# A change to a kernel

A Trainium2 kernel in raw Bass. Each change is traced through the code before it is run; then its result is given, and at the end why.

## The inputs

From the reference program:

~~~python
D_MODEL = 2048
BATCH = 1
SEQ = 256
DEPTH = 1
ATT_HEADS = 16
ATT_KV_HEADS = 2
HEAD_DIM = 64
ATT_WIDTH = ATT_HEADS * HEAD_DIM
KV_WIDTH = ATT_KV_HEADS * HEAD_DIM
GROUP = ATT_HEADS // ATT_KV_HEADS
WINDOW = 128
BLOCK = 128
ROT_DIM = HEAD_DIM // 4
ROPE_THETA = 500000.0
HG_HEADS = 8
HG_EXPAND = 128
HG_HEAD_V = 128
HG_F_WIDTH = HG_HEADS * HG_EXPAND
HG_V_WIDTH = HG_HEADS * HG_HEAD_V
CHUNK = 64
N_LB = DEPTH + 1
FFN_HIDDEN = ((8 * D_MODEL // 3 + 255) // 256) * 256
N_MOD = 6
IN_COLS = ATT_WIDTH + 2 * KV_WIDTH + 2 * HG_F_WIDTH + 2 * HG_V_WIDTH + 2 * D_MODEL
EPS = 1e-6
PLE_DIM = 256
ATT_HEAD_DIM = 64
ATT_WIDTH_2 = D_MODEL // 2
ATT_HEADS_2 = ATT_WIDTH_2 // ATT_HEAD_DIM
BAND_CHUNKS = 9
MAX_REL_DIST = 256
GLA_HEADS = 4
GLA_WIDTH = D_MODEL // 2
GLA_DV = GLA_WIDTH // GLA_HEADS
GLA_KEY_WIDTH = GLA_WIDTH // 2
GLA_DK = GLA_KEY_WIDTH // GLA_HEADS
GLA_GATE_RANK = 16
GLA_GATE_TAU = 16.0
MIX_WIDTH = ATT_WIDTH_2 + GLA_WIDTH
D_FF = 5632
CONV_WIDTH = 3
def setup_inputs(seed=0):
    out = dict(first_inputs(seed))
    for name, value in second_inputs(seed + 1).items():
        if name != "x":
            out[name + "_2"] = value
    return out
def setup_inputs(seed=0):
    import zlib
    import numpy as np
    out = dict(_drawn_inputs(seed))
    spreads = {}
    factors = {'attn_sinks': 2.68,
     'hg_lower_bounds': 3.502,
     'gla_norm_w_2': 3.563,
     'b_ffn_conv_2': 4.668,
     'norm_ple_w_2': 27.221,
     'att_rel_bias_2': 3.854}
    for name, (base, spread) in spreads.items():
        noise = np.random.default_rng([zlib.crc32(name.encode()), seed]).standard_normal(out[name].shape)
        drawn = base * np.exp(spread * noise) if base else spread * noise
        out[name] = __import__('jax').numpy.asarray(drawn.astype(out[name].dtype))
    for name, factor in factors.items():
        out[name] = (out[name] * factor).astype(out[name].dtype)
    return out
~~~

## The kernel

This version passes the check below. Parts that the changes do not touch are left out, as marked.

~~~python
from contextlib import ExitStack, contextmanager
import numpy as np
import concourse.bass as bass
from concourse import mybir
from concourse.alu_op_type import AluOpType as ALU
ACT = mybir.ActivationFunctionType
AX_X = mybir.AxisListType.X
F32 = mybir.dt.float32
F32R = mybir.dt.float32r
I32 = mybir.dt.int32
P = 128
TOK = 256
TT = TOK // P
D = 2048
KD = D // P
# ... lines 16 to 55 left out
class Phase:
    def __init__(self, plan, iters, groups, mod=None, quarters=False, pair0=0, tight=False):
# ... lines 58 to 116 left out
        plan.fill = [a + iters * b for a, b in zip(plan.fill, per)]
# ... lines 118 to 125 left out
        plan.q = [a + iters * b for a, b in zip(plan.q, self.qper)]
# ... lines 127 to 133 left out
        after = self.split_turn
# ... lines 135 to 162 left out
    def free(self, i, g):
        p = self.pair[g]
        return 1 + self.q0[p] + i * self.qper[p] + self.use[g]
# ... lines 166 to 169 left out
        self.n, self.split, self.fill, self.q, self.mod_units = 0, 0, [0] * 4, [0, 0], 0
# ... lines 171 to 177 left out
        self.up1, self.down1 = [], []
# ... lines 179 to 185 left out
        self.up2, self.down2 = [], []
# ... lines 187 to 305 left out
def build_program(nc, a, out):
    plan = Plan()
    bank0, bank_full0 = bank_bases(plan)
    with ExitStack() as ctx:
        def sb(name, shape, dt=F32):
            return ctx.enter_context(nc.sbuf_tensor(name, shape, dt))
# ... lines 312 to 319 left out
        h_both = sb("h_both", [P, 2, KD, TOK], F32R)
        h_hi, h_lo = h_both[:, 0, :, :], h_both[:, 1, :, :]
# ... lines 322 to 327 left out
        ident = sb("ident", [P, P])
# ... lines 329 to 340 left out
        r_row = sb("r_row", [P, TOK])
# ... lines 342 to 439 left out
        pairs = ctx.enter_context(nc.psum_tensor("psum", [P, 4, COLS], F32))
        psum = [pairs[:, 2 * n:2 * n + 2, :] for n in range(2)]
        bank = ctx.enter_context(nc.psum_tensor("bank", [P, 4, COLS], F32))
# ... lines 443 to 449 left out
        psum_free = [sem("psum_free0"), sem("psum_free1")]
        bank_full = [sem(f"bank_full{n}") for n in range(4)]
        bank_free = [sem(f"bank_free{n}") for n in range(4)]
# ... lines 453 to 465 left out
        def fill(name, b, k=0):
            return 1 + bank0[name][b] + k
# ... lines 468 to 537 left out
        def sum_pe(pe, acc, o, as_rows):
            if as_rows:
                return pe.matmul(o, ones[:], acc, start=True, stop=True, skip_group_check=True)
            for f in range(4):
                part = slice(f * P, (f + 1) * P)
                mm = pe.matmul(o[:, f:f + 1], acc[:, part], ones[:, 0:1], start=(f == 0), stop=(f == 3),
                               skip_group_check=True)
# ... lines 545 to 550 left out
        def mod_pe(pe, ph, i, g, only=None):
            for n, due in enumerate(ph.sums):
                if (due != g) if only is None else n != only:
# ... lines 554 to 558 left out
                pe.wait_ge(bank_free[3], fill(stage, 3, k))
# ... lines 560 to 562 left out
        def mod_dve(dve, ph, i, g, only=None):
            for n, due in enumerate(ph.sums):
                if (due != g) if only is None else n != only:
# ... lines 566 to 595 left out
        def split_w_lo(dve, ph, i, first, last):
            for idx in range(first, last):
                m, slot, _, _, rs, h, full, ncol = ph.half(i, idx)
                for kind, turn, n, number, inc in ph.vector_items(i, idx):
                    if kind == "mod":
                        add_mod(dve, ph, turn, n, number, inc)
                        continue
                    dve.wait_ge(split_hi, m + 1)
                    nc.vector.tensor_tensor(w_lo[:, slot, :, 0:ncol],
                                            raw[:, rs, 2 * h:2 * h + 2, 0:ncol],
                                            w_hi[:, slot, :, 0:ncol].bitcast(F32),
                                            ALU.subtract).then_inc(split_lo, inc)
        def span(ph, g, final=False, part=None):
            first = (ph.end[g - 1] if g else 0) + 4
            last = ph.end[g] + 4
            if part is not None:
# ... lines 612 to 615 left out
        def products(pe, ph, i, g, hi, lo, k_first=0, transposed=False, ready=None,
# ... lines 617 to 620 left out
            if part[0] == 0:
                pe.wait_ge(psum_free[ph.pair[g]], ph.free(i, g))
            for idx in range(start + part[0], start + part[1]):
# ... lines 624 to 627 left out
                if ready:
                    tile_ready(pe, ready, (k_first + ph.halves[idx][3]) // 2)
                for kk in range(2):
# ... lines 631 to 634 left out
                    if not transposed:
                        for t in range(TT):
                            o = ps[:, t, 0:ncol]
                            xh, xl = hi[:, k, t * P:(t + 1) * P], lo[:, k, t * P:(t + 1) * P]
                            pe.matmul(o, xh, wh[:, 0:ncol], start=first, stop=False,
                                      skip_group_check=True)
                            pe.matmul(o, xh, wl[:, 0:ncol], start=False, stop=False,
                                      skip_group_check=True)
                            mm = pe.matmul(o, xl, wh[:, 0:ncol], start=False, stop=last,
                                           skip_group_check=True)
                    else:
                        for f in range(-(-ncol // P)):
# ... lines 647 to 649 left out
                            pe.matmul(o, fh, hi[:, k, :], start=first and f % 2 == 0, stop=False,
                                      skip_group_check=True)
                            pe.matmul(o, fh, lo[:, k, :], start=False, stop=False,
                                      skip_group_check=True)
                            mm = pe.matmul(o, fl, hi[:, k, :], start=False, stop=last,
                                           skip_group_check=True)
                mm.then_inc(w_used, inc)
        x_t = tokbuf[:].rearrange("p t d -> p (t d)").rearrange("p (k t) -> p k t", t=TOK)
        def first_products(pe, q, g):
            ph = plan.first
            for h in range(2):
# ... lines 661 to 664 left out
                for kk in range(2):
# ... lines 666 to 668 left out
                    if g < 3:
                        for t in range(TT):
                            o = psum[g][:, t, :] if g < 2 else bank[:, 1, t * ncol:(t + 1) * ncol]
                            xh, xl = h_hi[:, k, t * P:(t + 1) * P], h_lo[:, k, t * P:(t + 1) * P]
                            pe.matmul(o, xh, wh[:, 0:ncol], start=begin and (g < 2 or t == 0), stop=False,
                                      skip_group_check=True)
                            pe.matmul(o, xh, wl[:, 0:ncol], start=False, stop=False,
                                      skip_group_check=True)
                            mm = pe.matmul(o, xl, wh[:, 0:ncol], start=False, stop=end,
                                           skip_group_check=True)
                    else:
                        for f in range(4):
                            o = bank[:, 2 + f // 2, (f % 2) * TOK:(f % 2 + 1) * TOK]
                            fh, fl = wh[:, f * P:(f + 1) * P], wl[:, f * P:(f + 1) * P]
                            pe.matmul(o, fh, h_hi[:, k, :], start=begin and f % 2 == 0, stop=False,
                                      skip_group_check=True)
                            pe.matmul(o, fh, h_lo[:, k, :], start=False, stop=False,
                                      skip_group_check=True)
                            mm = pe.matmul(o, fl, h_hi[:, k, :], start=False, stop=end,
                                           skip_group_check=True)
                mm.then_inc(w_used, inc)
        def ada_sum_pe(pe, q):
            pe.wait_ge(sem("ada_used"), 4 + 8 * (q + 1))
            pe.wait_ge(bank_free[0], fill("ada", 0, q))
            for n in range(8):
                mm = pe.matmul(bank[:, 0, n:n + 1], ada_acc[:, q % 2, n // 4, (n % 4) * P:(n % 4 + 1) * P],
                               ones[:, 0:1], start=(n == 0), stop=(n == 7), skip_group_check=True)
# ... lines 696 to 715 left out
        def first_h_dve(dve, chain, q):
# ... lines 717 to 738 left out
            for h in range(2):
# ... lines 740 to 742 left out
                nc.vector.tensor_tensor(h_lo[:, k:k + 2, :], tmp[:, h], h_hi[:, k:k + 2, :].bitcast(F32),
                                        ALU.subtract).then_inc(sem("first_lo"), 1)
        def first_h_act(act, q):
            for h in range(2):
                k = 4 * q + 2 * h
                act.wait_ge(sem("first_scaled"), 2 * q + h + 1)
                nc.scalar.activation(h_hi[:, k:k + 2, :], tmp[:, h], ACT.Copy).then_inc(sem("first_hi"), 1)
# ... lines 750 to 752 left out
        def proj_products(pe, n):
            ph = plan.proj[n]
            for idx in range(len(ph.halves)):
# ... lines 756 to 758 left out
                if c == 0:
                    pe.wait_ge(psum_free[ph.pair[j]], ph.free(0, j))
                for k in range(2):
                    wh, wl = w_hi[:, slot, k, 0:COLS // 2], w_lo[:, slot, k, 0:COLS // 2]
                    for t in range(TT):
                        o = psum[ph.pair[j]][:, t, c * COLS // 2:(c + 1) * COLS // 2]
                        xh, xl = p_hi[:, k, t * P:(t + 1) * P], p_lo[:, k, t * P:(t + 1) * P]
                        pe.matmul(o, xh, wh, start=k == 0 and c == 0, stop=False, skip_group_check=True)
                        pe.matmul(o, xh, wl, start=False, stop=False, skip_group_check=True)
                        mm = pe.matmul(o, xl, wh, start=False, stop=k == 1 and c == 1, skip_group_check=True)
# ... lines 769 to 772 left out
        def transpose_pair_pe(pe, stage, src, b, r=None, first=0):
            pe.wait_ge(bank_free[b % 4], fill(stage, b % 4, b // 4))
            for k in range(2):
                for t in range(TT):
                    o = bank[:, b % 4, (2 * k + t) * P:(2 * k + t + 1) * P]
                    tile = src[:, t, (first + 2 * b + k) * P:(first + 2 * b + k + 1) * P]
                    if r is None:
                        mm = pe.transpose(o, tile, ident[:])
                    else:
                        mm = pe.matmul(o, tile, diag[:, t, :], start=(k == 0 and t == 0),
                                       stop=(k == 1 and t == 1), skip_group_check=True)
            mm.then_inc(bank_full[b % 4], 1)
        def r_row_pe(pe, stage, b, r):
            pe.wait_ge(sem("rms"), r + 1)
            pe.wait_ge(bank_free[b], fill(stage, b))
            for t in range(TT):
                mm = pe.matmul(bank[:, b, t * P:(t + 1) * P], stats[:, r, 2 + t:3 + t].to_broadcast([P, P]),
                               ident[:], start=t == 0, stop=t == TT - 1, skip_group_check=True)
            mm.then_inc(bank_full[b], 1)
        def keep_busy(pe, ready, n):
            pe.wait_ge(*ready)
            for k in range(n):
                pe.matmul(bank[:, 3, :].rearrange("p (s t) -> p s t", s=2), h_hi[:, k % KD, 0:P],
                          h_both[:, :, k % KD, :], start=True, stop=True, skip_group_check=True)
        def up_products(pe, ph, i, g, stage, ready=None, part=(0, 8)):
            region = pairs if g == 0 else bank
            if part[0] == 0:
                if g == 0 and ready:
                    for n in range(2):
                        pe.wait_ge(psum_free[n], ph.free(i, n))
                if g:
                    for b in range(4):
                        pe.wait_ge(bank_free[b], fill(stage, b, i))
            start, stop = (ph.end[g - 1] if g else 0), ph.end[g]
            def half(idx, fs):
                _, slot, inc, m, *_ = ph.half(i, idx)
                pe.wait_ge(split_lo, 8 + m + 1)
                for kk in range(2):
                    k = ph.halves[idx][3] + kk
                    first = idx == start and kk == 0
                    last = idx == stop - 1 and kk == 1
                    for f in fs:
                        cols_ = slice(f * P, (f + 1) * P)
                        pe.matmul(region[:, f, :].rearrange("p (s t) -> p s t", s=2),
                                  w_hi[:, slot, kk, cols_], h_both[:, :, k, :], start=first, stop=False,
                                  skip_group_check=True)
                        mm = pe.matmul(region[:, f, TOK:], w_lo[:, slot, kk, cols_], h_both[:, 0, k, :],
                                       start=False, stop=last, skip_group_check=True)
                if 3 in fs:
                    mm.then_inc(w_used, inc)
            if g == 0 and not ready:
                for fs in ((0, 1), (2, 3)):
                    pe.wait_ge(psum_free[fs[0] // 2], ph.free(i, fs[0] // 2))
# ... lines 826 to 828 left out
            for idx in range(start + part[0], start + part[1]):
                if ready:
                    tile_ready(pe, ready, ph.halves[idx][3] // 2)
                half(idx, range(4))
        def normed_products(pe, ph, stage, r, transposed=False, up=None):
            for b in range(4):
                transpose_pair_pe(pe, stage, x, b, r)
            for h in range(KD // 2):
                if up:
                    up_products(pe, ph, 0, 0, up, ready=stage, part=(h, h + 1))
                else:
                    products(pe, ph, 0, 0, h_hi, h_lo, transposed=transposed, ready=stage, part=(h, h + 1))
                if h < 4:
                    transpose_pair_pe(pe, stage, x, 4 + h, r)
        def split_act(act, stage, hi, tiles, gain=None, shift=None, between=None, ahead=4):
            for b in range(tiles // 2):
                if between and b > ahead:
                    split_w_hi(act, between, 0, b - 1, b)
                if shift is not None:
# ... lines 848 to 852 left out
                if gain is None:
# ... lines 854 to 862 left out
            if between:
                split_w_hi(act, between, 0, 7, 8)
        def gained_pair_act(act, stage, b, gain):
            act.wait_ge(bank_full[b % 4], filled(stage, b % 4, b // 4))
            for k in range(2):
                f = 2 * b + k
                nc.scalar.activation(h_hi[:, f, :], bank[:, b % 4, k * TOK:(k + 1) * TOK], ACT.Identity,
                                     scale=gain[:, f:f + 1]).then_inc(sem(f"{stage}_hi"), 1)
        def gained_pair_dve(dve, stage, b, gain):
            dve.wait_ge(sem(f"{stage}_hi"), 2 * b + 2)
            for k in range(2):
                f = 2 * b + k
                ins = nc.vector.scalar_tensor_tensor(
                    h_lo[:, f, :], bank[:, b % 4, k * TOK:(k + 1) * TOK], gain[:, f:f + 1],
                    h_hi[:, f, :].bitcast(F32), ALU.mult, ALU.subtract)
            ins.then_inc(bank_free[b % 4], 1)
        def split_dve(dve, stage, hi, lo, tiles, gain=None, shift=None, row=None, between=None, ahead=4):
# ... lines 880 to 884 left out
            if shift is not None or row is not None:
                for b in range(tiles // 2):
# ... lines 887 to 889 left out
                    for k in range(2):
                        f = 2 * b + k
                        tile_ = bank[:, b % 4, k * TOK:(k + 1) * TOK]
                        if row is None:
                            ins = nc.vector.tensor_scalar(tmp[:, b % 2, k, :], tile_, gain[:, f:f + 1],
                                                          shift[:, f:f + 1], ALU.mult, ALU.add)
                        else:
                            ins = nc.vector.scalar_tensor_tensor(tmp[:, b % 2, k, :], tile_, gain[:, f:f + 1],
                                                                 row[:], ALU.mult, ALU.mult)
# ... lines 899 to 901 left out
                    if between and b > ahead:
                        split_w_lo(dve, between, 0, b - 1, b)
                lower(tiles // 2 - 1)
                if between:
                    split_w_lo(dve, between, 0, 7, 8)
                return
            for b in range(tiles // 2):
                if between and b > ahead:
                    split_w_lo(dve, between, 0, b - 1, b)
                if gain is None:
# ... lines 912 to 924 left out
            if between:
                split_w_lo(dve, between, 0, 7, 8)
# ... lines 927 to 942 left out
        def normed_dve(dve, r):
            dve.wait_ge(sem("rms"), r + 1)
            for t in range(TT):
                nc.vector.tensor_scalar(diag[:, t, :], ident[:], stats[:, r, 2 + t:3 + t], None,
# ... lines 947 to 988 left out
        def scores_pe(pe, r, b, q, k, k_tile):
            for hh in range(4):
# ... lines 991 to 994 left out
                pe.wait_ge(bank_free[hh], fill(f"attn{r}_s{b}", hh))
                pe.matmul(o[:, 0:P], q[rows_, h // 2, 0:P], kk[:, 0:P], start=True, stop=False,
                          skip_group_check=True)
                mm = pe.matmul(o[:, P:3 * P], q[rows_, h // 2, P:2 * P], kk, start=False, stop=True,
                               skip_group_check=True)
                mm.then_inc(bank_full[hh], 1)
        def toep_back(h, n):
            row = toep[:, h, 0:n]
            return bass.AP(tensor=row.tensor, offset=row.offset + n - 1, ap=[row.ap[0], [-1, n]])
# ... lines 1004 to 1034 left out
        def turn_pe(pe, r, b, s):
            pe.wait_ge(sem(f"attn{r}_exp"), EXPS[r] * (b + 1))
            for hh in range(4):
                pe.wait_ge(bank_free[hh], fill(f"attn{r}_t{b}", hh))
                for n in range(3):
                    mm = pe.transpose(bank[:, hh, n * P:(n + 1) * P], s[:, hh, n * P:(n + 1) * P],
                                      ident[:])
# ... lines 1042 to 1049 left out
        def values_pe(pe, r, b, p_, v):
            for hh in range(4):
                pe.wait_ge(bank_free[hh], emptied(f"attn{r}_t{b}", hh))
            pe.wait_ge(bank_free[0], fill(f"attn{r}_v{b}", 0))
# ... lines 1054 to 1081 left out
        def recurrence_keys_pe(pe, r, ready):
            heads, dv, q, k, kt, sc, v, st, _ = REC[r]
            per_bank = COLS // dv
            pe.wait_ge(sem(f"rec{r}_k_ready"), ready)
            for b in range(2 * heads // 4):
                o = KEY_BANK[r] + b
                pe.wait_ge(bank_free[o], fill(f"rec{r}_k", o))
# ... lines 1089 to 1093 left out
        def recurrence_updates_pe(pe, r, chunks):
# ... lines 1095 to 1098 left out
            for c in chunks:
                t, ps = chunk_place(c)
                for n in range(2):
                    b = 2 * (c % 2) + n
                    pe.wait_ge(bank_free[b], fill(f"rec{r}_u{c}", b))
# ... lines 1104 to 1109 left out
        def recurrence_outputs_pe(pe, r):
            heads, dv, q, k, kt, sc, v, st, _ = REC[r]
            per_bank = COLS // dv
            for b in range(4):
                pe.wait_ge(bank_free[b], fill(f"rec{r}_o", b))
# ... lines 1115 to 1218 left out
        def gain_of(name):
            return cols[:, ROW[name]:ROW[name] + KD]
# ... lines 1221 to 1314 left out
        def _(act):
# ... lines 1316 to 1365 left out
            for g in range(4, len(ph.groups)):
                for s, part in enumerate(parts(ph, g)):
# ... lines 1368 to 1384 left out
                    if part[1] == ph.end[g] - (ph.end[g - 1] if g else 0):
                        act.wait_ge(w_used, ph.done(0, g))
                        ps, free = psum[ph.pair[g]], psum_free[ph.pair[g]]
                        if g < 5:
                            nc.scalar.activation(qs[:, 4 * (g - 3):4 * (g - 2), :].rearrange("p h t -> p (h t)"),
                                                 ps[:].rearrange("p b c -> p (b c)"), ACT.Silu
                                                 ).then_inc(free, 1)
                        elif g < 7:
                            nc.scalar.activation(logf[:, 4 * (g - 5):4 * (g - 4), :].rearrange("p h t -> p (h t)"),
                                                 ps[:].rearrange("p b c -> p (b c)"), ACT.Sigmoid
                                                 ).then_inc(free, 1)
                        elif g < 9:
                            nc.scalar.activation(vh[:, :, (g - 7) * COLS:(g - 6) * COLS], ps[:], ACT.Copy
                                                 ).then_inc(free, 1)
                        elif g < 11:
                            nc.scalar.activation(
                                tokbuf[:, :, D // 2 + (g - 9) * COLS:D // 2 + (g - 8) * COLS],
                                ps[:], ACT.Sigmoid).then_inc(free, 1)
                        elif g < 19 and g % 2:
                            if g > 11:
                                act.wait_ge(psum_free[ph.pair[g - 1]], ph.freed(0, g - 1))
                            nc.scalar.activation(sig_a[:], ps[:], ACT.Sigmoid).then_inc(free, 1)
                        elif g < 27 and g % 2:
                            if g > 19:
                                act.wait_ge(psum_free[ph.pair[g - 1]], ph.freed(0, g - 1))
                            nc.scalar.activation(sig_b[:], ps[:], ACT.Sigmoid).then_inc(free, 1)
# ... lines 1411 to 1455 left out
                act.wait_ge(sem("norm1_scaled"), b + 1)
# ... lines 1457 to 1459 left out
                                         bias=mod_cols[:, 3 * KD + f:3 * KD + f + 1]).then_inc(sem("norm1_hi"), 1)
            split_w_hi(act, plan.up1[0], 0, 7, 8)
            for part, (g0, n) in enumerate(FFN_PARTS):
                ph = plan.up1[part]
                def up1_act(i, begun=0):
# ... lines 1465 to 1467 left out
                    nc.scalar.activation(act_g[:], pairs[:, :, TOK:], ACT.Copy).then_inc(sem("gate_low"), 1)
# ... lines 1469 to 1507 left out
            for g in range(len(ph.groups)):
                for s, part in enumerate(parts(ph, g)):
# ... lines 1510 to 1531 left out
                    if g in (4, 5, 9, 10, 11, 12) and s == 2:
                        act.wait_ge(w_used, ph.done(0, g))
                        ps, free = psum[ph.pair[g]], psum_free[ph.pair[g]]
# ... lines 1535 to 1545 left out
                        ins.then_inc(free, 1)
# ... lines 1547 to 1685 left out
        def _(dve):
# ... lines 1687 to 1776 left out
            for g in range(4, len(ph.groups)):
                for s, part in enumerate(parts(ph, g)):
# ... lines 1779 to 1843 left out
                    if at == (19, 0):
                        split_dve(dve, "heads0", rec_hi, rec_lo, HG_W // P)
# ... lines 1846 to 1849 left out
                    if at == (26, 0):
                        split_dve(dve, "merged_a", h_hi, h_lo, 8)
                    if at == (26, 1):
                        split_dve(dve, "merged_b", h_hi[:, 8:, :], h_lo[:, 8:, :], 4)
                    if at == (27, 0):
                        split_dve(dve, "merged_c", h_hi[:, 12:, :], h_lo[:, 12:, :], 4)
# ... lines 1856 to 1878 left out
            split_w_lo(dve, plan.up1[0], 0, 3, 4)
            dve.wait_ge(bank_full[3], filled("r_row1", 3))
            nc.vector.tensor_copy(r_row[:], bank[:, 3, 0:TOK]).then_inc(bank_free[3], 1)
            dve.wait_ge(bank_free[3], emptied("r_row1", 3))
            def lower1(b):
                dve.wait_ge(sem("norm1_hi"), 2 * b + 2)
                for k in range(2):
                    f = 2 * b + k
                    ins = nc.vector.scalar_tensor_tensor(
                        h_lo[:, f, :], tmp[:, b % 2, k, :], mod_cols[:, 3 * KD + f:3 * KD + f + 1],
                        h_hi[:, f, :].bitcast(F32), ALU.add, ALU.subtract)
                ins.then_inc(bank_free[b % 4], 1)
            for b in range(KD // 2):
# ... lines 1892 to 1894 left out
                for k in range(2):
                    f = 2 * b + k
                    ins = nc.vector.scalar_tensor_tensor(
                        tmp[:, b % 2, k, :], bank[:, b % 4, k * TOK:(k + 1) * TOK], a_cols[:, 1, f:f + 1], r_row[:],
                        ALU.mult, ALU.mult)
                ins.then_inc(sem("norm1_scaled"), 1)
                if b:
                    lower1(b - 1)
                if b > 4:
                    split_w_lo(dve, plan.up1[0], 0, b - 1, b)
            lower1(KD // 2 - 1)
            split_w_lo(dve, plan.up1[0], 0, 7, 8)
            for part, (g0, n) in enumerate(FFN_PARTS):
                ph = plan.up1[part]
                def up1_dve(i, begun=0):
                    split_w_lo(dve, ph, i, *span(ph, 0, part=(begun, 8)))
                    dve.wait_ge(sem("gate_low"), g0 + i + 1)
                    nc.vector.tensor_tensor(act_g[:], pairs[:, :, 0:TOK], act_g[:], ALU.add
# ... lines 1913 to 1916 left out
                    split_w_lo(dve, ph, i, *span(ph, 1))
# ... lines 1918 to 1935 left out
                def down1_dve(i):
                    for g in range(2):
# ... lines 1938 to 1940 left out
                        split_w_lo(dve, ph, i, *span(ph, g, part=(0, last - 2)))
# ... lines 1942 to 1944 left out
                        split_w_lo(dve, ph, i, *span(ph, g, part=(last - 2, last - part)))
                        if part == 1:
# ... lines 1947 to 1957 left out
                            if i + g < 2:
                                split_w_lo(dve, ph, i, *span(ph, g, part=(last - 1, last)))
# ... lines 1960 to 1970 left out
            for b in range(KD // 2):
                if b >= 4:
                    split_w_lo(dve, plan.mix_in2, 0, b - 1, b)
                gained_pair_dve(dve, "norm2", b, gain_of("norm_mix_w_2"))
                if b < 2:
                    residual_columns_dve(dve, 3, 2 + b)
            split_w_lo(dve, plan.mix_in2, 0, 7, 8)
            part_sums_dve(dve, 4, part_sq[:, 1])
            ph = plan.mix_in2
            for g in range(len(ph.groups)):
                for s, part in enumerate(parts(ph, g)):
                    at = g, s
                    if at == (0, 0):
                        split_w_lo(dve, ph, 0, *span(ph, 0, part=(4, 8)))
                    elif g:
                        split_w_lo(dve, ph, 0, *span(ph, g, part=part if at != (7, 2) else (6, 7)))
                    if at == (0, 2):
                        dve.wait_ge(bank_full[0], filled("r_row", 0))
                        nc.vector.tensor_copy(r_row[:], bank[:, 0, 0:TOK]).then_inc(bank_free[0], 1)
                        dve.wait_ge(bank_free[0], emptied("r_row", 0))
                    if at == (4, 1):
                        dve.wait_ge(bank_full[1], filled("low_rank", 1))
                        nc.vector.tensor_tensor(gate_lr[:], bank[0:RANK, 1, 0:TOK], r_row[0:RANK, :], ALU.mult
                                                ).then_inc(bank_free[1], 1)
                    if g in (0, 1, 2, 3, 6, 7) and s == 2:
                        dve.wait_ge(w_used, ph.done(0, g))
                        flat = psum[ph.pair[g]][:].rearrange("p b (f t) -> p (b f) t", t=TOK)
                        per_token = r_row[:].unsqueeze(1).to_broadcast([P, 4, TOK])
# ... lines 1999 to 2005 left out
                    if at == (7, 2):
                        split_w_lo(dve, ph, 0, *span(ph, 7, part=(7, 8)))
# ... lines 2008 to 2031 left out
                    if at == (10, 1):
                        split_dve(dve, "att1", att1_hi, att1_lo, A2 // P)
# ... lines 2034 to 2055 left out
                    if at == (12, 1):
                        split_dve(dve, "ple", p_hi, p_lo, 2)
# ... lines 2058 to 2073 left out
                        recurrence_states_dve(dve, 1, (2,))
                    if at == (14, 0):
                        recurrence_sums_dve(dve, 1)
                    if at == (14, 1):
                        recurrence_outputs_dve(dve, 1)
                    if at == (15, 1):
                        split_dve(dve, "heads1", h_hi[:, A2 // P:, :], h_lo[:, A2 // P:, :],
                                  GLA_W // P)
            ph = plan.mix_out2
            with turns(dve, ph.iters) as i:
                for g in range(2):
                    split_w_lo(dve, ph, i, *span(ph, g, part=(0, 3)))
                    dve.wait_ge(w_used, ph.done(i, g))
                    xs = x[:, :, bass.ds(i * 2 * COLS + g * COLS, COLS)]
                    pair = ph.pair[g]
# ... lines 2089 to 2099 stand in the diff
                    for g in range(2):
                        split_w_lo(dve, ph, i, *span(ph, g, part=(1 if g else begun, 8)))
                        dve.wait_ge(sem("conv_low"), 2 * (g0 + i) + g + 1)
                        nc.vector.tensor_tensor(conv_in, (pairs if g == 0 else bank)[:, :, 0:TOK], conv_in,
                                                ALU.add).then_inc(sem("conv_in"), 1)
                        dve.wait_ge(sem("conv_in"), 2 * (g0 + i) + g + 1)
                        if g == 0:
                            for n_ in range(2):
                                dve.sem_inc(psum_free[n_], 1)
                        else:
                            for b in range(4):
                                dve.sem_inc(bank_free[b], 1)
                        if g == 0:
                            split_w_lo(dve, ph, i, *span(ph, 1, part=(0, 1)))
                        dst = (act_g, act_u)[g]
# ... lines 2115 to 2131 left out
                if part == 0:
                    with turns(dve, ph.iters) as i:
                        for g in range(2):
                            split_w_lo(dve, ph, i, *span(ph, g))
# ... lines 2136 to 2139 left out
                for c in range(D // COLS):
                    i, g = c // 2, c % 2
                    split_w_lo(dve, ph, i, *span(ph, g, part=(0, 4)))
                    if c:
                        for b in (2 * c - 2, 2 * c - 1):
                            gained_pair_dve(dve, "norm4", b, gain_of("norm_ple_w_2"))
                    split_w_lo(dve, ph, i, *span(ph, g, part=(4, 2 * n)))
# ... lines 2147 to 2149 left out
            split_w_lo(dve, plan.ple, 0, 0, 4)
            for b in (6, 7):
                gained_pair_dve(dve, "norm4", b, gain_of("norm_ple_w_2"))
            part_sums_dve(dve, 6, part_sq4[:])
            split_w_lo(dve, plan.ple, 0, 4, 8)
# ... lines 2155 to 2157 left out
            for g in range(last):
                split_w_lo(dve, ph, 0, *span(ph, g, True, part=(0 if g else 4, 8)))
# ... lines 2160 to 2168 left out
            split_w_lo(dve, ph, 0, *span(ph, last, True))
# ... lines 2170 to 2189 left out
        def _(pool):
# ... lines 2191 to 2194 left out
            def keep_where(view, base, channel, pattern, fill_value, op=ALU.is_ge):
                chain(nc.gpsimd.affine_select(out=view, in_=view, compare_op=op, fill=fill_value,
# ... lines 2197 to 2204 left out
            chain(nc.gpsimd.memset(ident[:], 0.0))
            nc.gpsimd.affine_select(out=ident[:], in_=ident[:], compare_op=ALU.not_equal, fill=1.0,
# ... lines 2207 to 2291 left out
            for part, (g0, n) in enumerate(FFN_PARTS):
                ph = plan.up1[part]
# ... lines 2294 to 2308 left out
            for part, (g0, n) in enumerate(FFN_PARTS):
                ph = plan.up2[part]
# ... lines 2311 to 2327 left out
        def _(pe):
# ... lines 2329 to 2331 left out
            pe.wait_ge(bank_free[0], fill("c", 0))
            pe.transpose(bank[:, 0, 0:KD], rows[0:KD, :], ident[0:KD, 0:KD]).then_inc(bank_full[0], 1)
            def gram(stage, stationary, moving, nbanks):
                for b in range(nbanks):
                    pe.wait_ge(bank_free[b], fill(stage, b))
                    for n in range(4):
                        z = 4 * b + n
                        part = slice((z % 2) * P, (z % 2 + 1) * P)
                        mm = pe.matmul(bank[:, b, n * P:(n + 1) * P], stationary[:, z // 2, part],
                                       moving[:, z // 2, part], start=(n == 0), stop=(n == 3),
                                       skip_group_check=True)
# ... lines 2343 to 2346 left out
            pe.wait_ge(bank_free[0], fill("cols", 0))
            pe.transpose(bank[:, 0, 0:N_ROWS], rows[0:N_ROWS, :], ident[0:N_ROWS, 0:N_ROWS]
                         ).then_inc(bank_full[0], 1)
            pe.wait_ge(sem("bias_full"), 16)
            pe.wait_ge(bank_free[0], fill("bias", 0))
            pe.transpose(bank[:, 0, 0:2 * KD], bias_rows[:], ident[0:2 * KD, 0:2 * KD]
# ... lines 2353 to 2355 left out
            for n in range(2):
                pe.wait_ge(psum_free[n], plan.first.free(0, n))
# ... lines 2358 to 2365 left out
            for g in range(4, len(ph.groups)):
                for s, part in enumerate(parts(ph, g)):
                    at = g, s
                    if g in (20, 22, 24, 26):
                        products(pe, ph, 0, g, rec_hi, rec_lo, ready="heads0" if g == 20 else None, part=part)
                    elif g == 27:
                        products(pe, ph, 0, g, h_hi, h_lo, ready=MERGED, part=part)
                    elif g in (12, 14, 16, 18):
                        products(pe, ph, 0, g, att_hi, att_lo, ready="att0" if g == 12 else None, part=part)
                    else:
                        products(pe, ph, 0, g, h_hi, h_lo, transposed=4 <= g < 7, part=part)
                    if at in ((5, 0), (5, 1)):
                        pe.wait_ge(sem("roped"), 4)
                        for b in (range(4) if s == 0 else (4,)):
                            name = "rope" if b < 4 else "rope4"
                            pe.wait_ge(bank_free[b % 4], fill(name, b % 4))
                            for n in range(2):
                                for t in range(TT):
                                    pair = 2 * b + n
                                    mm = pe.transpose(
                                        bank[:, b % 4, (2 * n + t) * P:(2 * n + t + 1) * P],
                                        qk_tok[:, t, 2 * pair:2 * pair + 2, :].rearrange("p h d -> p (h d)"),
                                        ident[:])
# ... lines 2389 to 2414 left out
                    if at == (17, 0):
                        recurrence_updates_pe(pe, 0, (0, 1))
                    if at == (17, 1):
                        recurrence_updates_pe(pe, 0, (2,))
                    if at == (17, 2):
                        recurrence_outputs_pe(pe, 0)
                    if at == (19, 0):
                        pe.wait_ge(sem("heads0_ready"), 1)
                        transpose_pe(pe, "heads0", tokbuf, HG_W // P, first=D // 2 // P)
                    if at == (26, 0):
                        pe.wait_ge(sem("merged_sum"), 2)
                        transpose_pe(pe, "merged_a", tokbuf, 8)
                    if at == (26, 1):
                        pe.wait_ge(sem("merged_sum"), 3)
                        transpose_pe(pe, "merged_b", tokbuf, 4, first=8)
# ... lines 2430 to 2442 stand in the diff
                    transpose_pair_pe(pe, "norm1", x, 4 + h)
            for part, (g0, n) in enumerate(FFN_PARTS):
                ph = plan.up1[part]
                if part == 0:
                    up_products(pe, ph, 0, 1, "up1_0")
                with turns(pe, ph.iters, 1 - part) as i:
                    for g in range(2):
                        up_products(pe, ph, i, g, f"up1_{part}")
                ph = plan.down1[part]
                with turns(pe, ph.iters) as i:
                    for g in range(2):
                        last = ph.end[g] - (ph.end[g - 1] if g else 0)
                        products(pe, ph, i, g, hid_hi, hid_lo, hidden=(sem("hid_lo"), g0 + 2, g),
                                 part=(0, last - 2))
                        mod_pe(pe, ph, i, g)
                        products(pe, ph, i, g, hid_hi, hid_lo, hidden=(sem("hid_lo"), g0 + 2, g),
                                 part=(last - 2, last))
            ph = plan.mix_in2
            keep_busy(pe, (bank_free[3], fill("norm2", 3)), 20)
# ... lines 2462 to 2464 left out
            for h in range(KD // 2):
                products(pe, ph, 0, 0, h_hi, h_lo, transposed=True, ready="norm2", part=(h, h + 1))
# ... lines 2467 to 2469 left out
            r_row_pe(pe, "r_row", 0, 4)
            for g in range(1, len(ph.groups)):
                for s, part in enumerate(parts(ph, g)):
                    at = g, s
                    if g < 13:
                        products(pe, ph, 0, g, h_hi, h_lo, transposed=g < 4 or g in (6, 7, 8), part=part)
                    else:
                        products(pe, ph, 0, g, att1_hi, att1_lo, ready="att1" if g == 13 else None, part=part)
# ... lines 2478 to 2489 left out
                    if at == (9, 2):
                        pe.wait_ge(bank_free[1], emptied("low_rank", 1))
                        pe.wait_ge(sem("w_up_g_full"), 16)
                        for f in range(GLA_H):
                            if f % 2 == 0:
                                pe.wait_ge(bank_free[f // 2], fill("gate", f // 2))
                            mm = pe.matmul(bank[:, f // 2, (f % 2) * TOK:(f % 2 + 1) * TOK],
                                           w_up_g[:, f * P:(f + 1) * P], gate_lr[:], start=(f % 2 == 0),
                                           stop=(f % 2 == 1), skip_group_check=True)
# ... lines 2499 to 2507 left out
                    if at == (2, 1):
                        pe.wait_ge(sem("conv_full"), 32)
                        for b in range(4):
                            pe.wait_ge(bank_free[b], fill("conv", b))
                            pe.transpose(bank[:, b, 0:nconv], conv_rows[:, b, :], ident[0:nconv, 0:nconv]
                                         ).then_inc(bank_full[b], 1)
                    if at == (4, 0):
                        pe.wait_ge(sem("lr_lo"), 1)
                        pe.wait_ge(bank_free[1], fill("low_rank", 1))
                        o = bank[0:RANK, 1, 0:TOK]
                        for k in range(KD):
                            pe.matmul(o, lr_hi[:, k, :], h_hi[:, k, :], start=k == 0, stop=False,
                                      skip_group_check=True)
                            pe.matmul(o, lr_hi[:, k, :], h_lo[:, k, :], start=False, stop=False,
                                      skip_group_check=True)
                            mm = pe.matmul(o, lr_lo[:, k, :], h_hi[:, k, :], start=False, stop=k == KD - 1,
                                           skip_group_check=True)
# ... lines 2525 to 2540 left out
            with turns(pe, ph.iters) as i:
                for g in range(2):
                    products(pe, ph, i, g, h_hi[:, A2 // P:, :], h_lo[:, A2 // P:, :],
                             ready="heads1" if g == 0 else None)
            for b in range(3):
                pe.wait_ge(psum_free[ph.pair[b // 2]], ph.freed(0, b // 2))
                transpose_pair_pe(pe, "norm3", x, b)
# ... lines 2548 to 2550 left out
            transpose_pair_pe(pe, "norm3", x, 3)
            for h in range(KD // 2):
                up_products(pe, plan.up2[0], 0, 0, "up2_0", ready="norm3", part=(h, h + 1))
                if h < 4:
                    transpose_pair_pe(pe, "norm3", x, 4 + h)
            for part, (g0, n) in enumerate(FFN_PARTS):
                ph = plan.up2[part]
# ... lines 2558 to 2580 left out
            products(pe, plan.ple, 0, 0, h_hi, h_lo, ready="norm4")
            ph, last = plan.ple, len(plan.ple.groups) - 1
            for g in range(1, last):
                products(pe, ph, 0, g, h_hi, h_lo)
            products(pe, ph, 0, last, h_hi, h_lo, part=(0, 4))
            for t in range(TT):
                o = psum[ph.pair[last]][:, t, :]
                used = 0
                for idx in range(ph.end[last] - 4, ph.end[last]):
# ... lines 2590 to 2593 left out
                    for kk in range(2):
                        k = ph.halves[idx][3] + kk
                        wh, wl = w_hi[:, slot, kk, :], w_lo[:, slot, kk, :]
                        xh, xl = h_hi[:, k, t * P:(t + 1) * P], h_lo[:, k, t * P:(t + 1) * P]
                        pe.matmul(o, xh, wh, start=False, stop=False, skip_group_check=True)
                        pe.matmul(o, xh, wl, start=False, stop=False, skip_group_check=True)
                        mm = pe.matmul(o, xl, wh, start=False, stop=k == KD - 1, skip_group_check=True)
# ... lines 2601 to 2604 left out
_INS = ["x", "c", "positions", "w_ada", "b_ada", "g_pre_mix", "g_post_mix", "g_pre_ffn",
# ... lines 2606 to 2608 left out
        "norm_ffn_w_2", "w_ffn_up_2", "w_ffn_conv_2", "b_ffn_conv_2", "w_ffn_down_2",
# ... lines 2610 to 2626 left out
~~~

## The check

Each version is built for the chip and then run in the instruction-level simulator with its race detector on. The run must end, and the outputs must be finite and agree with the reference within bounds. A version can fail by a data race, a semaphore race, a deadlock, NaN or inf, wrong values, a read of memory that it has not written, or a refusal by the build. The simulator fills memory that was never written with NaN and refuses most reads of bytes that still belong to an earlier tile.

## Change 1, to the kernel above

~~~diff
--- before.py
+++ after.py
@@ -2089,11 +2089,11 @@
                     nc.vector.tensor_tensor(xs, xs, psum[pair][:], ALU.add).then_inc(psum_free[pair], 1)
                     split_w_lo(dve, ph, i, *span(ph, g, part=(3, 4)))
             part_sums_dve(dve, 5, part_sq[:, 0])
-            split_w_lo(dve, plan.up2[0], 0, 0, 2)
+            split_w_lo(dve, plan.up2[0], 0, 0, 1)
             dve.wait_ge(bank_full[3], filled("r_row3", 3))
             nc.vector.tensor_copy(r_row[:], bank[:, 3, 0:TOK]).then_inc(bank_free[3], 1)
             dve.wait_ge(bank_free[3], emptied("r_row3", 3))
-            split_dve(dve, "norm3", h_hi, h_lo, KD, gain_of("norm_ffn_w_2"), row=r_row, between=plan.up2[0], ahead=2)
+            split_dve(dve, "norm3", h_hi, h_lo, KD, gain_of("norm_ffn_w_2"), row=r_row, between=plan.up2[0], ahead=1)
             for part, (g0, n) in enumerate(FFN_PARTS):
                 ph = plan.up2[part]
                 def up2_dve(i, begun=0):
@@ -2430,13 +2430,17 @@
                     if at == (27, 0):
                         pe.wait_ge(sem("merged_sum"), 4)
                         transpose_pe(pe, "merged_c", tokbuf, 4, first=12)
-            keep_busy(pe, (bank_free[3], fill("r_row1", 3)), 18)
+            keep_busy(pe, (bank_free[3], fill("r_row1", 3)), 20)
             for b in range(3):
                 pe.wait_ge(sem("x_ready"), 2 * (b // 2 + 1))
                 transpose_pair_pe(pe, "norm1", x, b)
-            keep_busy(pe, (bank_free[3], fill("r_row1", 3)), 14)
+            keep_busy(pe, (bank_free[3], fill("r_row1", 3)), 22)
             r_row_pe(pe, "r_row1", 3, 2)
             transpose_pair_pe(pe, "norm1", x, 3)
+            pe.wait_ge(psum_free[1], plan.up1[0].free(0, 1))
+            for k in range(4):
+                pe.matmul(pairs[:, 3, 0:TOK], ident[:], x[:, 0, k * TOK:(k + 1) * TOK], start=True, stop=True,
+                          skip_group_check=True)
             for h in range(KD // 2):
                 up_products(pe, plan.up1[0], 0, 0, "up1_0", ready="norm1", part=(h, h + 1))
                 if h < 4:
~~~

### Trace

1. The hunks in order.
 - `split_w_lo(dve, plan.up2[0], 0, 0, 2)` becomes `0, 0, 1`: DVE lower-half splits of up2 weights before the `r_row3` copy; touches `w_lo`, `split_lo`.
 - `split_dve(..., "norm3", ..., ahead=2)` becomes `ahead=1`: same splits, interleaved among the norm3 tiles.
 - `keep_busy(..., 18)` becomes 20 and `keep_busy(..., 14)` becomes 22: dummy matmuls into `bank[:, 3, :]`.
 - New on PE: `pe.wait_ge(psum_free[1], plan.up1[0].free(0, 1))` and four matmuls into `pairs[:, 3, 0:TOK]` from `ident` and `x[:, 0, ...]`.

2. Do the split indices of norm3 stay complete? In `split_dve` with a row, `if between and b > ahead: split_w_lo(dve, between, 0, b - 1, b)`, then `split_w_lo(dve, between, 0, 7, 8)`. With `ahead=1`, b = 2..7 gives indices 1..6, the tail gives 7, and the earlier call gives 0. With `ahead=2`, b = 3..7 gave 2..6, the first call 0 and 1. Each index 0..7 is done once in both forms, in the same order.

3. Can moving index 1 close a cycle? Index 1 now runs on DVE after norm3 tiles 0..2 are scaled (tile 2 at b=2, and the lower part of an earlier tile). PE issues `transpose_pair_pe` for b = 0..3 before the first `up_products(... part=(0, 1))`, so DVE tiles 0..2 need nothing from up2 products. `half(0)` needs `split_lo` for index 0, done early. Then PE transposes pair 4, which needs bank 0 freed by tile 0's lower. `half(1)` waits for index 1, issued at b=2, and tile 2 needs only pair 2. Tile 4 needs pair 4, issued after `half(0)`. At b=7, index 6 follows; pair 7 is issued after `half(3)`, which needs index 3, issued at b=4. No cycle appears. The wait for `split_hi` of index 1 is on ACT: its own `ahead` is unchanged, and ACT runs its splits no later than the default `ahead=4` pattern or its own call permits; ACT waits on the scaled tiles, not on `split_lo` in the printed lines.

4. Does the DVE order break the w_lo slot waits? `split_w_lo` writes `w_lo[:, slot, ...]` after `split_hi`; order among indices is unchanged, so counts of `split_lo` keep their meaning.

5. Is a longer `keep_busy` in bank 3 safe? It waits `bank_free[3]` at `fill("r_row1", 3)`, so the bank is empty. It reads `h_hi` and `h_both`, read-only use. The second call repeats the same wait, already met. All these matmuls have `start=True`; `r_row_pe` then starts bank 3 with `start=t == 0`, on the same in-order queue. The Trainium skill's PSUM page says matmuls complete in program order, so the row overwrites the garbage. The counts change only time. `k % KD` for k up to 21 wraps at 16; k = 0..15 is reached already with 18.

6. Are h_hi or h_lo written by ACT or DVE while `keep_busy` reads? ACT's norm1 writes of `h_hi` wait `norm1_scaled`. DVE's scaling follows `dve.wait_ge(bank_full[3], filled("r_row1", 3))`, an increment by `r_row_pe`, after both keep_busy calls. So the reads precede those writes.

7. The new wait: `plan.up1[0].free(0, 1)`. `free(i, g)` is `1 + q0[p] + i*qper[p] + use[g]` with `p = pair[g]`. In `up_products` with `g == 0 and ready`, the code does `for n in range(2): pe.wait_ge(psum_free[n], ph.free(i, n))`, so `free(0, 1)` for `psum_free[1]` is exactly the wait that PE meets a few lines later. Its satisfaction rests on drains of the last products, not on norm1 after pair 3. No cycle: x_ready already depends on the residual drain that reads those pairs.

8. Legality of `pairs[:, 3, 0:TOK]` output. `pairs` is `[P, 4, COLS]`, index 3 lies in `psum[1]`, which is slots 2 and 3, matching the wait. Width 256 fp32 fits one bank. Operands: `ident` is F32 [P, P]; `x[:, 0, k*TOK:(k+1)*TOK]`, for k = 3 ending at 1024 within D = 2048. Both operands F32, as in `pe.transpose(o, tile, ident[:])` over `x`; `transpose_pair_pe` also matmuls F32 `x` against `diag`. A mixed F32/F32R pair does not occur.

9. Is `x` stable and written? Pairs b = 0..2 wait `x_ready` up to `2 * (2 // 2 + 1)` = 4, covering columns 0..767 at least, and b = 3 is tiles 6,7, columns 768..1023, transposed without a further wait. The new reads cover columns 0..1023 of token tile 0, within the range those transposes read. Later DVE writes of `x` happen after down1 drains, which need later PE work.

10. Does garbage in slot 3 corrupt up_products? `half` for f = 3 starts with `start=first` over the full 512 columns `(s t)`, clearing the bank and overwriting. No reader increments or reads between; `mm.then_inc` is absent, and later PE increments complete after it. Collision: ACT and DVE leave pair 1 after the wait.

11. Forecast: the riskiest access is the write to `pairs[:, 3, 0:TOK]`, closed by the new wait equal to the one in `up_products` and by `start=first`. A pass is expected.

Verdict before the run: it passes the check (chance of passing: 88 in 100).

### Result

The version passed the check.

## Why change 1 passed

A near version failed with a data race:

~~~text
RaceCondition: Single-core race (core 0)
WRITE(h_both) without proper synchronization with prior op READ(h_both) which is PE instruction #3544, but this WRITE is only synchronized with PE instructions through #3539.
Prior Instruction I-13414 :  PE Matmult wait:S[psum_free1]>=15 out=[dt.float32@psum_set+1536:[[2048, 128], [1, 512]]] in=[dt.float32r@h_both_set:[[8192, 128], [4096, 2], [1, 256]], dt.float32r@h_both_set:[[8192, 128], [1, 128]]] start_tensor_calc=True stop_tensor_calc=True tile_size=(128, 128) tile_position=(0, 0) 
[cut]
~~~

From that version to this one:

~~~diff
--- before.py
+++ after.py
@@ -790,8 +790,8 @@
                                ident[:], start=t == 0, stop=t == TT - 1, skip_group_check=True)
             mm.then_inc(bank_full[b], 1)
-        def keep_busy(pe, ready, n, into=None):
+        def keep_busy(pe, ready, n):
             pe.wait_ge(*ready)
             for k in range(n):
-                pe.matmul((bank[:, 3, :] if into is None else into).rearrange("p (s t) -> p s t", s=2), h_hi[:, k % KD, 0:P],
+                pe.matmul(bank[:, 3, :].rearrange("p (s t) -> p s t", s=2), h_hi[:, k % KD, 0:P],
                           h_both[:, :, k % KD, :], start=True, stop=True, skip_group_check=True)
         def up_products(pe, ph, i, g, stage, ready=None, part=(0, 8)):
@@ -2438,5 +2438,8 @@
             r_row_pe(pe, "r_row1", 3, 2)
             transpose_pair_pe(pe, "norm1", x, 3)
-            keep_busy(pe, (psum_free[1], plan.up1[0].free(0, 1)), 9, into=pairs[:, 3, :])
+            pe.wait_ge(psum_free[1], plan.up1[0].free(0, 1))
+            for k in range(4):
+                pe.matmul(pairs[:, 3, 0:TOK], ident[:], x[:, 0, k * TOK:(k + 1) * TOK], start=True, stop=True,
+                          skip_group_check=True)
             for h in range(KD // 2):
                 up_products(pe, plan.up1[0], 0, 0, "up1_0", ready="norm1", part=(h, h + 1))
~~~

The riskiest place is the added PE work after `transpose_pair_pe(pe, "norm1", x, 3)`. By then `r_row_pe` and the pairs have been issued, so DVE can scale tiles and ACT can write `h_hi`, half of `h_both`, as soon as `norm1_scaled` lets it.

The added matmuls read only `ident` and `x`: `pe.matmul(pairs[:, 3, 0:TOK], ident[:], x[:, 0, k * TOK:(k + 1) * TOK], ...)`. They therefore share nothing with the norm1 writes of `h_both`. Their output lies in `psum[1]`, guarded by `pe.wait_ge(psum_free[1], plan.up1[0].free(0, 1))`, and `up_products` later overwrites it with `start=first`.

The near version put `keep_busy(..., 9, into=pairs[:, 3, :])` there, which reads `h_hi` and `h_both`. The message shows such a matmul: `wait:S[psum_free1]>=15`, reading `h_both`. The later WRITE of `h_both` was ordered only through PE #3539, while the read was #3544. The writer is not named; it is likely ACT's norm1 write, whose chain reaches PE through `bank_full[3]`, incremented by `r_row_pe` just before the four transposes of pair 3; the numbers #3539 and #3544 fit that. The rule comes from the message: a write needs synchronization with another engine's prior read of the same bytes. The two `keep_busy` calls of the norm1 stage precede `r_row_pe`, whose `bank_full[3]` increment gates the scaling.

On a chip. No chip run of this version is shown, and a pass in the simulator leaves that open.

The trace in hindsight. The forecast was right. Step 6 decided it: the `h_both` reads of both `keep_busy` calls come before `r_row_pe`, whose increment DVE awaits before scaling. Steps 7, 8 and 10 close the `pairs` write. Step 11 ranks that write riskiest; the near run shows that the operand read was the exposed side, which step 9 does check here for `x`.

Step 5's "k = 0..15 is reached already with 18" is true of the first call; the second had 14, so there k reached 13, and 22 now covers 0..15. The added reads are safe by step 6.

Step 3's remark on ACT's `ahead` rests on left-out lines. Step 9's column coverage by `x_ready` also rests on left-out increments. The pass settles both for the simulator.

To carry over. When filler matmuls are added on PE, check their operands as well as their output: a read issued after the last increment that another engine's write of the same bytes waits for is unordered with that write, unless PE has itself waited for that write before the read.
